# A change to a kernel

A Trainium2 kernel in raw Bass. Each change is traced through the code before it is run; then its result is given, and at the end why.

## The inputs

From the reference program:

~~~python
D_MODEL = 1024
BATCH = 1
SEQ = 256
DEPTH = 2
HEAD_DIM = 64
ROPE_DIM = HEAD_DIM // 4
ROPE_THETA = 500000.0
Q_BLOCK = 128
FOX_HEADS = D_MODEL // (2 * HEAD_DIM)
NSA_HEADS = D_MODEL // (2 * HEAD_DIM)
NSA_KV_GROUPS = 2
NSA_HPG = NSA_HEADS // NSA_KV_GROUPS
CMP_BLOCK = 32
CMP_STRIDE = 16
CMP_HIDDEN = 2 * HEAD_DIM
SLC_BLOCK = 64
SLC_TOPK = 16
WINDOW = 512
DIFF_HEADS = D_MODEL // (2 * HEAD_DIM)
MEM_TOKENS = 256
MEM_HEADS = 4
D_FF = 256 * math.ceil(8 * D_MODEL / 3 / 256)
N_EVEN = (DEPTH + 1) // 2
N_ODD = DEPTH // 2
RMS_EPS = 1e-6
FOX_W = FOX_HEADS * HEAD_DIM
NSA_W = NSA_HEADS * HEAD_DIM
NSA_KV_W = NSA_KV_GROUPS * HEAD_DIM
EVEN_SPLITS = (FOX_W, FOX_W, FOX_W, FOX_HEADS, NSA_W) + (NSA_KV_W,) * 6 + (3 * NSA_HEADS,)
EVEN_IN = sum(EVEN_SPLITS)
MIX_W = FOX_W + NSA_W
DIFF_QK_W = DIFF_HEADS * 2 * HEAD_DIM
DIFF_V_W = DIFF_HEADS * 2 * HEAD_DIM
ODD_IN = 2 * DIFF_QK_W + DIFF_V_W
MEM_W = MEM_HEADS * HEAD_DIM
GRID_W = 64
EPS = 1e-6
NA_HEADS = 8
def setup_inputs(seed=0):
    out = dict(first_inputs(seed))
    for name, value in second_inputs(seed + 1).items():
        if name != "x":
            out[name + "_2"] = value
    return out
def setup_inputs(seed=0):
    import zlib
    import numpy as np
    out = dict(_drawn_inputs(seed))
    spreads = {}
    factors = {'ev_cmp_pos_k': 8.0,
     'ev_cmp_pos_v': 3.152,
     'od_subln_g': 4.622,
     'ffn1_norm_2': 4.678,
     'na_q_norm_2': 8.0,
     'na_k_norm_2': 8.0,
     'na_rpb_2': 26.411,
     'gla_gf_bias_2': 55.808,
     'gla_gb_bias_2': 57.512,
     'gla_out_norm_2': 7.679,
     'mla_cq_norm_2': 8.0,
     'mla_ckv_norm_2': 6.295,
     'mla_q_norm_2': 8.0,
     'mla_k_norm_2': 8.0,
     'ffn2_norm_2': 4.799,
     'gla_gf_up_2': 8.0,
     'gla_gb_up_2': 8.0}
    for name, (base, spread) in spreads.items():
        noise = np.random.default_rng([zlib.crc32(name.encode()), seed]).standard_normal(out[name].shape)
        drawn = base * np.exp(spread * noise) if base else spread * noise
        out[name] = __import__('jax').numpy.asarray(drawn.astype(out[name].dtype))
    for name, factor in factors.items():
        out[name] = (out[name] * factor).astype(out[name].dtype)
    return out
~~~

## The kernel

This version passes the check below. Parts that the changes do not touch are left out, as marked.

~~~python
import itertools
import math
from collections import namedtuple
from contextlib import ExitStack
import numpy as np
import concourse.bass as bass
from concourse import mybir
F32 = mybir.dt.float32
F32R = mybir.dt.float32r
BF16 = mybir.dt.bfloat16
I32 = mybir.dt.int32
ALU = mybir.AluOpType
ACT = mybir.ActivationFunctionType
AX = mybir.AxisListType
P = 128
T = 256
TT = T // P
D = 1024
KD = D // P
# ... lines 20 to 28 left out
NC = (T - CMP_BLOCK) // CMP_STRIDE + 1
D_FF = 2816
# ... lines 31 to 43 left out
GRID_W = 64
NA_H = 8
# ... lines 46 to 68 left out
TBL_W = TBL_HI - TBL_LO
SLOT = 2048
RAW_SLOTS = 6
# ... lines 72 to 77 stand in the diff
    p = np.arange(P)
    t = np.arange(T)
    parts = {}
# ... lines 81 to 102 left out
    half = MLA_ROPE // 2
# ... lines 104 to 115 left out
        arrays.append(np.concatenate(cols, axis=1))
# ... lines 117 to 152 left out
    def up(self, k=1):
        self.n += k
        return self.sem, k
    def now(self):
        return self.sem, self.n
Marks = namedtuple("Marks", "pe act dve pool")
Norm = namedtuple("Norm", "turn split rest")
class Bank:
# ... lines 161 to 164 left out
        self.drained = start
# ... lines 166 to 169 left out
    def drained(self, mark):
# ... lines 171 to 185 left out
class Unit:
    def __init__(self, shape, parts, split=True):
        self.shape, self.parts, self.split = shape, parts, split
        self.used = self.landed = None
        self.whole = self.own = False
# ... lines 191 to 196 stand in the diff
    units = []
    nk = W.shape[0] // P
    for c, n in chunks:
# ... lines 200 to 202 left out
        for k0 in range(0, nk, kk):
# ... lines 204 to 206 left out
def memory_units(wk, wv):
    units = []
    for k0 in range(0, KD, KD // 2):
        src = [w[k0 * P:(k0 + KD // 2) * P, :].rearrange("(k p) n -> p k n", p=P) for w in (wk, wv)]
        units.append(Unit((KD // 2, 2 * MEM_H * HD), lambda v, src=src: [
            (v[:, :, 0:MEM_H * HD], src[0]), (v[:, :, MEM_H * HD:2 * MEM_H * HD], src[1])]))
# ... lines 213 to 234 stand in the diff
            later = memory_units(a["ca_wk"][1], a["ca_wv"][1])
            units += memory_units(a["ca_wk"][0], a["ca_wv"][0]) + later[0:1]
            for m in "kv":
# ... lines 238 to 241 left out
        else:
            units += gemm_units(a["od_w_in"][0], DIFF_CHUNKS)
            units += half_units(a["od_w_out"][0], 0) + half_units(a["od_w_out"][0], KD // 2)
        units += gemm_units(a["ca_wq"][l], chunked(MEM_H * HD))
# ... lines 246 to 256 stand in the diff
        units += gates[1][:half] + gemm_units(a["mla_w_uq_2"][l], MLA_CHUNKS) + gates[1][half:]
# ... lines 258 to 265 stand in the diff
        place = {"next": -(-nc.sbuf_base // 32) * 32}
        def sb(name, shape, dt=F32, over=None):
            size = -(-int(np.prod(shape[1:])) * (2 if dt is BF16 else 4) // 32) * 32
# ... lines 269 to 279 left out
        h_hi = sb("h_hi", [P, KD, T], F32R)
        h_lo = sb("h_lo", [P, KD, T], F32R)
        hT2 = sb("hT2", [P, KD, T])
        o_buf = sb("o_buf", [P, TT, D])
        early = sb("early", [P, a["early"].shape[1]], over=("o_buf", 0))
        sq = sb("sq", [P, TT, D])
        z = sb("z", [P, TT, ZC["gates"]])
        FF_N = 2 * TT * FF_CHUNK
        ff_hid = sb("ff_hid", [P, 2, TT, FF_CHUNK], over=("z", 0))
        ff_silu = sb("ff_silu", [P, 2, TT, FF_CHUNK], over=("z", FF_N))
# ... lines 290 to 292 left out
        qT = sb("qT", [P, KD, T])
        kT = sb("kT", [P, KD, T])
        cq_hi = sb("cq_hi", [P, 2, T], F32R, over=("z", 768))
        cq_lo = sb("cq_lo", [P, 2, T], F32R, over=("z", ZC["gates"] + 768))
        y_hi = sb("y_hi", [P, KD // 2, T], F32R, over=("hT2", 0))
# ... lines 298 to 303 stand in the diff
        gain = sb("gain", [P, TT, D])
        oT_hi = sb("oT_hi", [P, KD // 2, T], F32R, over=("o_buf", D))
        oT_lo = sb("oT_lo", [P, KD // 2, T], F32R)
# ... lines 307 to 314 left out
        up = sb("up", [GLA_RANK + 1, 2, T])
# ... lines 316 to 327 left out
        pe_did = signal("pe_did")
        act_did = signal("act_did")
        dve_did = signal("dve_did")
# ... lines 331 to 334 left out
        more_landed = signal("more_landed")
        late_landed = signal("late_landed")
        gain_landed = [signal(f"gain_landed{i}") for i in range(4)]
# ... lines 338 to 344 stand in the diff
            u.slot, u.before = n % HI_SLOTS, rounds[n - HI_SLOTS] if n >= HI_SLOTS else None
        banks = [Bank(ctx.enter_context(nc.psum_tensor(f"bank{i}", [P, 512], F32)), dve_did.now()) for i in range(8)]
        turn = {"evac": 0, "gain": 0, "taken": 0, "loaded": 0, "parted": 0,
                "normed": [pool_did.now()] * TT, "under way": iter(()), "gentle": False, "steps": 0, "lag": LAG}
        own_units = [u for u in units if u.own]
        block = ctx.enter_context(nc.Block())
        def C(name, shape=None, rows_=P):
# ... lines 352 to 354 left out
        ident = C("ident")
# ... lines 356 to 363 left out
        def fill(n=1):
            while n > 0 and fillers:
                if next(fillers[0], None) is None:
                    fillers.pop(0)
                    continue
                n -= 1
                turn["steps"] += 1
# ... lines 371 to 385 stand in the diff
            u.asked = turn["steps"]
        def part(i, pieces=1):
            u = split_units[i]
            n = u.shape[0] * u.shape[1]
            hi = own_hi[:, 0:n] if u.own else w_hi[:, u.slot, 0:n]
            u.hi = hi.rearrange("p (a b) -> p a b", a=u.shape[0])
            raw_, lo_ = (v.rearrange("p a b -> p (a b)") for v in (u.raw, u.lo))
            def low(cs, rounded):
# ... lines 394 to 399 stand in the diff
                u.pieces.append((cs.stop, u.parted))
            behind = None
            for p0 in range(0, n, n // pieces):
                cs = slice(p0, p0 + n // pieces)
                @block.scalar
                def _(act):
                    act.wait_ge(*u.landed)
# ... lines 407 to 411 left out
                    elif u.before is not None:
                        act.wait_ge(*u.before.used)
                    act.copy(hi[:, cs], raw_[:, cs]).then_inc(*act_did.up())
# ... lines 415 to 422 left out
                yield True
        def load_first(n):
            for _ in range(n):
# ... lines 426 to 436 stand in the diff
                return True
            if u.before.used is None:
# ... lines 439 to 445 left out
                turn["loaded"] += 1
        def prepare_steps(pieces=1):
# ... lines 448 to 454 stand in the diff
                    pass
        def trickle(n=1):
# ... lines 457 to 460 left out
        def take(ahead=True, pieces=1):
# ... lines 462 to 474 left out
        def to_T(nblk, src, dst, width=P, scale=None, group=2, dst_lo=None, ready=None, fills=0, after=None,
                 times=None):
# ... lines 477 to 481 left out
        def to_T_steps(groups, nblk, src, dst, width=P, scale=None, group=2, dst_lo=None, ready=None, after=None,
                       times=None):
            before = marks() if after is None else after
            for b0 in range(0, nblk, group):
# ... lines 486 to 525 left out
                def _(act):
# ... lines 527 to 533 left out
                    elif scale is None:
                        act.copy(dst(b0, n), ps).then_inc(*act_did.up())
# ... lines 536 to 545 left out
                def _(dve):
                    dve.wait_ge(*act_did.now())
                    if scale is None:
                        dve.tensor_tensor(dst_lo(b0, n), ps, dst(b0, n).bitcast(F32),
                                          ALU.subtract).then_inc(*dve_did.up())
                    else:
                        for b in range(n):
                            dve.scalar_tensor_tensor(dst_lo(b0 + b, 1), ps[:, b:b + 1, :], scale(b0 + b),
                                                     dst(b0 + b, 1).bitcast(F32), ALU.mult,
                                                     ALU.subtract).then_inc(*dve_did.up())
# ... lines 556 to 562 left out
        def unit_steps(h, k0, u, nk, c, n, pair, there, evac, at=None):
# ... lines 564 to 566 left out
        def tile_steps(tt, h, k0, u, nk, c, n, pair, there, evac, at=None):
# ... lines 568 to 571 left out
            for ka in range(0, kk, step):
                last = ka + step == kk
                @block.tensor
                def _(pe):
                    if there is not None and (ka == 0 or there(k0 + ka + step) is not there(k0 + ka)):
                        turned = there(k0 + ka + step)
# ... lines 578 to 601 left out
        def gemm_steps(h, nk, chunks, evac, ready, by_block=False):
            if isinstance(ready, Marks):
                ready = Ready([ready], nk)
            for c, n in chunks:
                pair = [next_bank() for _ in range(TT)]
# ... lines 607 to 634 left out
        def gemm_by_tile(h, nk, chunks, evac, ready):
            whole = []
            for at, (c, n) in enumerate(chunks):
                pair = banks[4 + 2 * at:6 + 2 * at]
# ... lines 639 to 646 left out
        def gemm(h, nk, chunks, evac, ready=None):
# ... lines 648 to 685 left out
            def _(dve):
                if squared is not None:
                    dve.wait_ge(*squared)
                dve.wait_ge(*dve_did.now())
                dve.tensor_scalar(dst, dst, scale, eps, ALU.mult, ALU.add).then_inc(*dve_did.up())
            @block.gpsimd
            def _(pool):
                pool.wait_ge(*dve_did.now())
                pool.tensor_tensor(dst, dst, C("minus_half")[:, 0:n], ALU.pow).then_inc(*pool_did.up())
# ... lines 695 to 731 left out
        def scale_heads(dst, src, r, heads):
            w = src.shape[3]
            def part(eng, tt):
                return eng.tensor_tensor(dst[:, tt], src[:, tt],
                                         r[:, tt * heads:(tt + 1) * heads].unsqueeze(2).broadcast_to([P, heads, w]),
                                         ALU.mult)
# ... lines 738 to 755 left out
        def attention(groups, pT, after=None, plan=None):
# ... lines 757 to 766 left out
            def scores(i):
# ... lines 768 to 772 left out
                def _(pe):
# ... lines 774 to 784 left out
                    for tt in range(TT):
                        pairs = [g["qk"](j, tt) for j in range(2)]
                        for m in range(len(pairs[0])):
                            for j in range(2):
                                l, r = pairs[j][m]
                                mm = pe.matmul(tile(i, j, tt), l, r, start=(m == 0 and (tt == 0 or not masked)),
# ... lines 791 to 795 left out
                    if masked:
                        for j in range(2):
                            w = g["mask"].shape[2]
                            mm = pe.matmul(diagonal(i, j) if w == P else view(i, j)[:, :, 0:w], bf_ident[:, :], g["mask"],
# ... lines 800 to 872 left out
            def normed(i):
# ... lines 874 to 876 left out
                sums, recip = js[:, 8:12], js[:, 12:16]
# ... lines 878 to 900 left out
            def turned(i):
# ... lines 902 to 904 left out
                for j in range(2):
                    bank = next_bank()
                    @block.tensor
                    def _(pe):
                        pe.wait_ge(*bank.drained)
                        pe.wait_ge(*s["normed"][j])
# ... lines 911 to 916 left out
            def copied(i):
# ... lines 918 to 920 left out
                def _(act):
                    act.wait_ge(*s["turned"][0])
                    act.copy(pT[0:kw, 0, 0:w], s["tbanks"][0].t[0:kw, 0:w]).then_inc(*act_did.up())
                s["tbanks"][0].drained = act_did.now()
                @block.vector
                def _(dve):
                    dve.wait_ge(*s["turned"][1])
                    dve.tensor_copy(pT[0:kw, 1, 0:w], s["tbanks"][1].t[0:kw, 0:w]).then_inc(*dve_did.up())
                s["tbanks"][1].drained = dve_did.now()
            def summed(i):
                g, s = groups[i], st[i]
                kw = g["kw"]
                first = g.get("first", True)
# ... lines 934 to 970 left out
                if g["by"] == "rows":
                    @block.scalar
                    def _(act):
                        act.wait_ge(*full)
                        act.copy(g["out"], bank.t[:, 0:TT * P].rearrange("p (t w) -> p t w", t=TT)).then_inc(*act_did.up())
                    bank.drained = act_did.now()
                    return
                hi, lo = g["out"]
                w = T if g["by"] == "halves" else 2 * T
                @block.scalar
                def _(act):
                    act.wait_ge(*full)
                    act.copy(hi, bank.t[:, 0:w]).then_inc(*act_did.up())
                @block.vector
                def _(dve):
                    dve.wait_ge(*act_did.now())
                    dve.tensor_tensor(lo, bank.t[:, 0:w], hi.bitcast(F32), ALU.subtract).then_inc(*dve_did.up())
# ... lines 988 to 991 left out
            def begin(i):
# ... lines 993 to 1024 left out
        def ffn(ready, r, finish, following=None):
            before = marks()
            NF = D_FF // FF_CHUNK
# ... lines 1028 to 1033 stand in the diff
                def _(pe):
                    if k0 == 0:
                        for tt in tiles:
                            pe.wait_ge(*pair[c % 2][tt].drained)
                    pe.wait_ge(*u.parted)
# ... lines 1039 to 1050 left out
            def hidden(c, tiles=range(TT)):
                full = pe_did.now()
                for tt in tiles:
                    bank = pair[c % 2][tt]
                    @block.scalar
                    def _(act):
                        act.wait_ge(*full)
                        if c >= 2:
                            act.wait_ge(*hid_done[(c - 2, tt)])
                        elif c == 0:
                            act.wait_ge(*before.dve)
                            act.wait_ge(*turn["normed"][tt])
# ... lines 1063 to 1065 left out
                    def _(dve):
                        dve.wait_ge(*act_did.now())
                        dve.wait_ge(*turn["normed"][tt])
                        if c >= 2:
                            dve.wait_ge(*turned[c - 2])
# ... lines 1071 to 1080 stand in the diff
                            m = pe.transpose(bank.t[:, (b * TT + tt) * P:(b * TT + tt + 1) * P],
                                             ff_hid[:, c % 2, tt, b * P:(b + 1) * P], ident)
                    m.then_inc(*pe_did.up())
# ... lines 1084 to 1086 left out
                def _(act):
                    act.wait_ge(*turned[c])
                    if c >= 2:
                        act.wait_ge(*down_done[c - 2])
                    act.copy(ff_hi[:, c % 2, :, :], ps).then_inc(*act_did.up())
                @block.vector
                def _(dve):
                    dve.wait_ge(*act_did.now())
                    dve.tensor_tensor(ff_lo[:, c % 2, :, :], ps, ff_hi[:, c % 2, :, :].bitcast(F32),
                                      ALU.subtract).then_inc(*dve_did.up())
                split[c] = bank.drained = dve_did.now()
            def down(c, u, blocks=range(KB)):
                @block.tensor
                def _(pe):
# ... lines 1101 to 1103 left out
                    pe.wait_ge(*split[c])
                    pe.wait_ge(*u.parted)
                    for b in blocks:
                        for tt in range(TT):
                            ts_ = slice(tt * P, (tt + 1) * P)
                            for half in range(2):
                                m = three_products(pe, acc[tt * 2 + half].t[:, :], ff_hi[:, c % 2, b, ts_],
                                                   ff_lo[:, c % 2, b, ts_], u, b, slice(half * 512, (half + 1) * 512),
                                                   c == 0 and b == 0, c == NF - 1 and b == KB - 1)
                    m.then_inc(*pe_did.up())
# ... lines 1114 to 1119 stand in the diff
                def _(pe):
                    pe.wait_ge(*split[NF - 1])
                    pe.wait_ge(*u.parted)
# ... lines 1123 to 1130 left out
            first = [take(ahead=False), take(ahead=False)]
            for tt in range(TT):
                gate_up(0, first[0], 0, [tt])
                if tt == 0:
                    ready.later(banks[4:8])
# ... lines 1136 to 1156 stand in the diff
                    for done in [last_down(u, tt, half) for half in range(2)]:
                        finish(*done)
                return None
# ... lines 1160 to 1180 left out
        def add_half(tt, c, n, bank, full):
            @block.vector
            def _(dve):
                dve.wait_ge(*full)
                dve.wait_ge(*squares_read["x"])
                xs = x[:, tt, c:c + n]
                dve.scalar_tensor_tensor(xs, bank.t[:, :], 0.5, xs, ALU.mult, ALU.add).then_inc(*dve_did.up())
# ... lines 1188 to 1190 left out
        def begin_norm(src, col, r):
# ... lines 1192 to 1208 left out
            def split_half(tt, half, full, at_):
                ts_ = slice(tt * P, (tt + 1) * P)
                for q in (2 * half, 2 * half + 1):
# ... lines 1212 to 1220 left out
                    def _(dve):
                        dve.wait_ge(*act_did.now())
                        for b in range(2):
                            dve.scalar_tensor_tensor(h_lo[:, k0 + b, ts_], bank.t[:, b * P:(b + 1) * P], gains[b],
                                                     h_hi[:, k0 + b, ts_].bitcast(F32), ALU.mult,
                                                     ALU.subtract).then_inc(*dve_did.up())
# ... lines 1227 to 1238 left out
            first = {}
            def turn_first():
                first["full"], first["at"] = turn_tile(0, banks[0:4])
# ... lines 1242 to 1271 left out
        def load_gain(src):
# ... lines 1273 to 1275 left out
            def _(sp):
                sp.wait_ge(*gain_used[g])
                sp.dma_start(gain[:, g, :], src.partition_broadcast(P)).then_inc(*gain_landed[g].up(16))
# ... lines 1279 to 1281 left out
        class Sublayer:
# ... lines 1283 to 1285 left out
            def leave(self, tt, c, n, bank, full):
# ... lines 1287 to 1304 left out
                def end():
# ... lines 1306 to 1309 left out
            def summed(self, tt):
                @block.vector
                def _(dve):
                    dve.wait_ge(*self.squared)
                    dve.scalar_tensor_tensor(stat[:, 60 + tt:61 + tt], stat[:, 56 + tt:57 + tt], EPS,
                                             stat[:, 58 + tt:59 + tt], ALU.add, ALU.add).then_inc(*dve_did.up())
                @block.gpsimd
                def _(pool):
                    pool.wait_ge(*dve_did.now())
                    pool.tensor_tensor(stat[:, 60 + tt:61 + tt], stat[:, 60 + tt:61 + tt], C("minus_half")[:, 0:1],
                                       ALU.pow).then_inc(*pool_did.up())
                self.powered[tt] = pool_did.now()
            def multiply(self, tt, c, bank, squared):
                gv, landed, _ = self.gain
# ... lines 1324 to 1344 left out
        def blocks_of(hi, lo, n, first=0):
# ... lines 1346 to 1358 left out
        def _(sp):
            sp.dma_start(x[:, 0, :], a["x"][0, 0:P, :]).then_inc(*const_landed.up(16))
        landed = const_landed.now()
        load_first(1)
        @block.sync
        def _(sp):
            sp.dma_start(x[:, 1, :], a["x"][0, P:T, :]).then_inc(*second_landed.up(16))
# ... lines 1366 to 1368 left out
        def _(sp):
            sp.dma_start(const[:, FIRST:CONST_N], a["const"][:, FIRST:CONST_N]).then_inc(*more_landed.up(16))
        load_first(2)
        @block.sync
        def _(sp):
            sp.dma_start(early[:, :], a["early"]).then_inc(*late_landed.up(16))
            for at_, m in ((0, "k"), (HD, "k"), (2 * HD, "v")):
                sp.dma_start(w2_kv[:, at_:at_ + HD], a[f"ev_cmp_w2_{m}"][0]).then_inc(*late_landed.up(16))
            sp.dma_start(gate[:, :, :], a["mem"][0].rearrange("(t p) d -> p t d", p=P)).then_inc(*late_landed.up(16))
# ... lines 1378 to 1389 left out
        def _(dve):
            dve.wait_ge(*landed)
        @block.gpsimd
        def _(pool):
            pool.memset(rs[:, :], 1.0).then_inc(*pool_did.up())
        @block.scalar
        def _(act):
            act.wait_ge(*pool_did.now())
            act.activation(small[:, 0:1], rs[:, 31:32], ACT.Copy, scale=1.0).then_inc(*act_did.up())
            act.wait_ge(*landed)
        @block.gpsimd
        def _(pool):
            pool.wait_ge(*landed)
        bank = next_bank()
        @block.tensor
        def _(pe):
            pe.wait_ge(*landed)
            for tile in range(2):
                m = pe.transpose(bank.t[:, tile * P:(tile + 1) * P], rows[:, tile, :], ident)
            m.then_inc(*pe_did.up())
        full = pe_did.now()
# ... lines 1411 to 1419 left out
        bank.drained = dve_did.now()
        @block.scalar
        def _(act):
            act.wait_ge(*bank.drained)
        def rotate(v, heads, half, cos, sin, work=sq, before=None):
            x1, x2 = v[:, :, :, 0:half], v[:, :, :, half:2 * half]
            shape = [P, TT, heads, half]
# ... lines 1427 to 1470 left out
        def _(dve):
            dve.tensor_copy(bf_ident[:, :], ident).then_inc(*dve_did.up())
# ... lines 1473 to 1483 left out
            def _(dve):
                dve.wait_ge(*more_landed.now())
                dve.tensor_copy(bf_causal[:, :], causal[:, 0:P]).then_inc(*dve_did.up())
                dve.tensor_copy(bf_short[:, 0:TT * NC], C("cmp")).then_inc(*dve_did.up())
# ... lines 1488 to 1494 left out
        hi = float(np.float32(6.28125))
# ... lines 1496 to 1552 left out
        def memory_multiply(l, k0, at):
# ... lines 1554 to 1557 left out
            def keep(tt, c, n, bank, full):
                r = rs[:, 28 + tt:29 + tt]
                @block.scalar
                def _(act):
                    act.wait_ge(*full)
                    act.wait_ge(*mem_marks["normed"])
                    act.activation(memory_kv[l][:, tt, :], bank.t[:, 0:n], ACT.Copy, scale=r).then_inc(*act_did.up())
# ... lines 1565 to 1577 left out
        def out_steps(acc, h, k0, ready, leave=None):
# ... lines 1579 to 1586 left out
        def half_of_o(k0, after, scale=None):
# ... lines 1588 to 1592 left out
        def even_mixer(post_gain):
# ... lines 1594 to 1610 left out
                def _(dve):
                    dve.wait_ge(*logged)
                    for m in range(3):
                        dve.tensor_copy(lf3[:, :, 32 * m:32 * m + FOX_H], lfs).then_inc(*dve_did.up())
# ... lines 1615 to 1696 left out
            def compress():
# ... lines 1698 to 1707 left out
                for m, name in enumerate(("kc", "vc")):
                    for g in range(2):
                        bank = next_bank()
                        @block.tensor
                        def _(pe):
# ... lines 1713 to 1719 left out
                            for tt in range(TT):
                                src = z[:, tt, EV[name] + g * HD:EV[name] + (g + 1) * HD]
                                mm = pe.matmul(bank.t[HD:P, 0:T], src, C("shift", (TT,))[:, tt, :],
# ... lines 1723 to 1725 left out
                        def _(dve):
                            dve.wait_ge(*pe_did.now())
                            dve.tensor_copy(wins[m][:, g, :], bank.t[:, 0:T]).then_inc(*dve_did.up())
# ... lines 1729 to 1732 left out
                for m in range(2):
# ... lines 1734 to 1736 left out
                    def _(pe):
# ... lines 1738 to 1741 left out
                        for l in range(NL):
                            mm = pe.matmul(bank.t[:, 0:3 * NC].rearrange("p (g c) -> p g c", g=3), cw1.raw[:, l, :],
# ... lines 1744 to 1749 left out
                    def _(dve):
                        dve.wait_ge(*before.pool)
                        dve.wait_ge(*pe_did.now())
                        dve.tensor_copy(pos_h, bank.t[:, 2 * NC:2 * NC + 1]).then_inc(*dve_did.up())
# ... lines 1754 to 1760 left out
                    def _(act):
                        act.wait_ge(*positioned)
                        act.activation(hidden, bank.t[:, 0:2 * NC], ACT.Gelu_apprx_tanh,
                                       bias=sq[:, 0, 64 + m:65 + m]).then_inc(*act_did.up())
# ... lines 1765 to 1944 left out
                def _(dve):
                    dve.wait_ge(*squared)
                    for tt in range(TT):
                        dve.tensor_reduce(r[:, tt * HH:(tt + 1) * HH], v[:, tt], AX.X, ALU.add).then_inc(*dve_did.up())
# ... lines 1949 to 1976 left out
            first_half = out_steps(acc, h_in, 0, there["half"])
# ... lines 1978 to 2028 left out
                    def _(dve):
                        dve.wait_ge(*pe_did.now())
                        dve.tensor_scalar(qT[:, 0:PAIRS, ts_], ps, HD ** -0.5, None, ALU.mult).then_inc(*dve_did.up())
# ... lines 2032 to 2034 left out
                    def _(act):
                        act.wait_ge(*pe_did.now())
                        act.activation(qT[:, 0:PAIRS, ts_], ps, ACT.Copy, scale=HD ** -0.5).then_inc(*act_did.up())
# ... lines 2038 to 2102 left out
                    def _(act):
                        act.wait_ge(*full)
                        act.copy(pT_of(tt, j), bank.t[:, :]).then_inc(*act_did.up())
# ... lines 2106 to 2108 left out
                def _(dve):
                    dve.wait_ge(*full)
                    dve.tensor_copy(pT_of(tt, j), bank.t[:, :]).then_inc(*dve_did.up())
# ... lines 2112 to 2129 left out
                def _(act):
                    act.wait_ge(*pe_did.now())
                    act.copy(h_hi[:, 0:PAIRS, ts_], ps).then_inc(*act_did.up())
                @block.vector
                def _(dve):
                    dve.wait_ge(*act_did.now())
                    dve.tensor_tensor(h_lo[:, 0:PAIRS, ts_], ps, h_hi[:, 0:PAIRS, ts_].bitcast(F32),
                                      ALU.subtract).then_inc(*dve_did.up())
# ... lines 2138 to 2253 left out
            def _(pool):
                pool.wait_ge(*got)
                for tt in range(TT):
                    pool.tensor_tensor(bias_h[s][:, tt, :], bias_h[s][:, tt, :], C("na"), ALU.add).then_inc(
                        *pool_did.up())
# ... lines 2259 to 2261 left out
            def _(act):
                act.wait_ge(*after.pe)
                act.wait_ge(*after.act)
                act.wait_ge(*after.dve)
                act.activation(dst, src, ACT.Silu).then_inc(*act_did.up())
        gate_there, gate_used, mixed, last = {}, {}, {}, {}
        def start_gates(before, chunks=chunked(D)):
# ... lines 2269 to 2292 left out
                def _(pool):
                    pool.wait_ge(*dve_did.now())
                    pool.wait_ge(*mixed[(tt, c)])
                    pool.tensor_tensor(sum_, sum_, mine, ALU.add).then_inc(*pool_did.up())
# ... lines 2297 to 2462 left out
            def _(act):
                act.wait_ge(*pe_did.now())
                act.wait_ge(*before.dve)
                act.activation(dec, bank.t[:, 0:16], ACT.Exp).then_inc(*act_did.up())
# ... lines 2467 to 2641 left out
            def _(act):
                act.wait_ge(*summed.pe)
                act.wait_ge(*summed.dve)
                for tt in range(TT):
                    act.activation(squares[:, tt], ov[:, tt], ACT.Square).then_inc(*act_did.up())
# ... lines 2647 to 2965 left out
~~~

## The check

Each version is built for the chip and then run in the instruction-level simulator with its race detector on. The run must end, and the outputs must be finite and agree with the reference within bounds. A version can fail by a data race, a semaphore race, a deadlock, NaN or inf, wrong values, a read of memory that it has not written, or a refusal by the build. The simulator fills memory that was never written with NaN and refuses most reads of bytes that still belong to an earlier tile.

## Change 1, to the kernel above

~~~diff
--- before.py
+++ after.py
@@ -72,6 +72,7 @@
 HI_SLOTS = 3
 LAG = 1
 FF_CHUNK = 256
+FAST_PAIRS = (4, 8)
 PIECES = 4
 GLA_FILLS = (4, 8, 12, 4)
 def constants():
@@ -191,6 +192,10 @@
         self.opened = self.before = None
         self.at = self.asked = 0
         self.pieces = []
+        self.slot_before = self.place = None
+        self.pieces_n = 1
+        self.last_sum = None
+        self.summed = True
     def parted_upto(self, k):
         return next(mark for end, mark in self.pieces if end >= k * self.shape[1])
 def gemm_units(W, chunks):
@@ -213,22 +218,51 @@
     return units
 def half_units(W, k0):
     return gemm_units(W[k0 * P:(k0 + KD // 2) * P, :], chunked(D))
+Seven = namedtuple("Seven", "b11 b12 b21 b22 t1 t2 t3 t4")
 def ffn_units(wg, wu, wd):
-    units = []
     chunks = wd.shape[0] // FF_CHUNK
-    for c in range(chunks + 1):
-        if c < chunks:
-            for k0 in range(0, KD, KD // 2):
-                src = [w[k0 * P:(k0 + KD // 2) * P, c * FF_CHUNK:(c + 1) * FF_CHUNK].rearrange(
-                    "(k p) n -> p k n", p=P) for w in (wg, wu)]
-                units.append(Unit((KD // 2, 2 * FF_CHUNK), lambda v, src=src: [
-                    (v[:, :, 0:FF_CHUNK], src[0]), (v[:, :, FF_CHUNK:2 * FF_CHUNK], src[1])]))
-        if c >= 1:
-            src = wd[(c - 1) * FF_CHUNK:c * FF_CHUNK, :].rearrange("(k p) n -> p k n", p=P)
-            units.append(Unit((FF_CHUNK // P, D), lambda v, src=src: [(v, src)]))
-    return units
+    def gate_up(c, k0):
+        src = [w[k0 * P:(k0 + KD // 2) * P, c * FF_CHUNK:(c + 1) * FF_CHUNK].rearrange(
+            "(k p) n -> p k n", p=P) for w in (wg, wu)]
+        return Unit((KD // 2, 2 * FF_CHUNK), lambda v: [
+            (v[:, :, 0:FF_CHUNK], src[0]), (v[:, :, FF_CHUNK:2 * FF_CHUNK], src[1])])
+    def down(c):
+        src = wd[c * FF_CHUNK:(c + 1) * FF_CHUNK, :].rearrange("(k p) n -> p k n", p=P)
+        return Unit((FF_CHUNK // P, D), lambda v: [(v, src)])
+    loads, takes, sevens, owed, c = [], [], {}, [], 0
+    while c < chunks:
+        if c in FAST_PAIRS:
+            b11, b21, b12, b22 = [gate_up(c + m, k0) for m in range(2) for k0 in (0, KD // 2)]
+            t1, t2, t3, t4 = [Unit(b11.shape, None) for _ in range(4)]
+            for u in (b11, b21, b22, t1, t2, t3, t4):
+                u.summed, u.pieces_n = False, 2
+            sevens[c] = Seven(b11, b12, b21, b22, t1, t2, t3, t4)
+            before = down(c - 1)
+            loads += [b11, b12, b22, b21, before]
+            takes += [b11, t1, t2, b21, before, t3, t4, b22]
+            owed = [c, c + 1]
+            c += 2
+            continue
+        both = [gate_up(c, 0), gate_up(c, KD // 2)]
+        both += [down(m) for m in owed]
+        loads += both
+        takes += both
+        owed = [] if c + 1 in FAST_PAIRS else [c]
+        c += 1
+    both = [down(m) for m in owed]
+    return loads + both, takes + both, sevens
 def weight_stream(a):
-    units = []
+    loads, takes, sevens, units = [], [], [], []
+    def flush():
+        loads.extend(units)
+        takes.extend(units)
+        units.clear()
+    def feed_forward(*w):
+        flush()
+        first, second, third = ffn_units(*w)
+        loads.extend(first)
+        takes.extend(second)
+        sevens.append(third)
     for l in range(DEPTH):
         if l % 2 == 0:
             units += gemm_units(a["ev_w_in"][0], FOX_CHUNKS + NSA_CHUNKS)
@@ -246,11 +280,11 @@
         units[-1].own = True
         src = a["ca_wo"][l].rearrange("(k p) n -> p k n", p=P)
         units.append(Unit((MEM_H * HD // P, D), lambda v, src=src: [(v, src)]))
-        units += ffn_units(a["ffn_wg"][l], a["ffn_wu"][l], a["ffn_wd"][l])
+        feed_forward(a["ffn_wg"][l], a["ffn_wu"][l], a["ffn_wd"][l])
     for l in range(DEPTH):
         w_in = a["w_in_2"][l]
         gates = [gemm_units(w_in, [(ZC["gates"] + i * D + c, n) for c, n in chunked(D)]) for i in range(3)]
-        units += ffn_units(a["ffn1_w1_2"][l], a["ffn1_w3_2"][l], a["ffn1_w2_2"][l])
+        feed_forward(a["ffn1_w1_2"][l], a["ffn1_w3_2"][l], a["ffn1_w2_2"][l])
         units += gemm_units(w_in, IN_CHUNKS)
         units += gates[0] + gemm_units(a["w_br_na_2"][l], chunked(D))
         half = len(gates[1]) // 2
@@ -258,8 +292,8 @@
         units += gemm_units(a["mla_w_ukv_2"][l], chunked(MLA_H * (MLA_NOPE + MLA_V)))
         units += gemm_units(a["w_br_gla_2"][l], chunked(D)) + gates[2] + gemm_units(a["w_br_mla_2"][l], chunked(D))
         units += half_units(a["w_out_2"][l], 0) + half_units(a["w_out_2"][l], KD // 2)
-        units += ffn_units(a["ffn2_w1_2"][l], a["ffn2_w3_2"][l], a["ffn2_w2_2"][l])
-    return units
+        feed_forward(a["ffn2_w1_2"][l], a["ffn2_w3_2"][l], a["ffn2_w2_2"][l])
+    return loads, takes, sevens
 def program(nc, a, const_where, col_of, out):
     ctx = ExitStack()
     with ctx:
@@ -298,6 +332,14 @@
         y_lo = sb("y_lo", [P, KD // 2, T], F32R, over=("hT2", KD // 2 * T))
         own_hi = sb("own_hi", [P, SLOT], F32R, over=("hT2", 0))
         tmp = sb("tmp", [P, TT, D])
+        hn = sb("hn", [P, KD, T], over=("tmp", 0))
+        extra = [sb(f"extra_{name}", [P, SLOT], over=(name, 0)) for name in ("hT2", "o_buf", "tmp")]
+        extra_lo = [sb(f"extra_lo_{name}", [P, SLOT], F32R, over=(name, 0)) for name in ("hT2", "o_buf", "tmp")]
+        mixed_hi = sb("mixed_hi", [P, 7, KD // 2, P], F32R, over=("qT", 0))
+        mixed_raw = sb("mixed_raw", [P, 4, KD // 2, P], over=("z", 4 * FF_N))
+        mixed_lo = sb("mixed_lo", [P, 6, KD // 2, P], F32R, over=("z", 4 * FF_N))
+        mixed_last = sb("mixed_last", [P, KD // 2, P], F32R, over=("kT", KD * T - KD // 2 * P))
+        parts_of = sb("parts_of", [P, 4, 2 * FF_CHUNK], over=("sq", 0))
         raw = sb("raw", [P, RAW_SLOTS, SLOT])
         w_lo = sb("w_lo", [P, RAW_SLOTS, SLOT], F32R, over=("raw", 0))
         w_hi = sb("w_hi", [P, HI_SLOTS, SLOT], F32R)
@@ -338,7 +380,9 @@
         slot_landed = [signal(f"slot_landed{i}") for i in range(RAW_SLOTS)]
         out_landed = signal("out_landed")
         misc_landed = signal("misc_landed")
-        units = weight_stream(a)
+        loads, units, sevens = weight_stream(a)
+        for n, u in enumerate(loads):
+            u.place, u.slot_before = n % RAW_SLOTS, loads[n - RAW_SLOTS] if n >= RAW_SLOTS else None
         split_units = [u for u in units if u.split]
         rounds = [u for u in split_units if not u.own]
         for n, u in enumerate(rounds):
@@ -371,15 +415,15 @@
                 if turn["gentle"]:
                     trickle()
         def load(i):
-            u = units[i]
+            u = loads[i]
             n = u.shape[0] * u.shape[1]
-            slot = i % RAW_SLOTS
+            slot = u.place
             u.raw = raw[:, slot, 0:n].rearrange("p (a b) -> p a b", a=u.shape[0])
             u.lo = w_lo[:, slot, 0:n].rearrange("p (a b) -> p a b", a=u.shape[0])
             @block.sync
             def _(sp):
-                if i >= RAW_SLOTS:
-                    sp.wait_ge(*units[i - RAW_SLOTS].used)
+                if u.slot_before is not None:
+                    sp.wait_ge(*u.slot_before.used)
                 for dst, src in u.parts(u.raw):
                     sp.dma_start(dst, src).then_inc(*slot_landed[slot].up(16))
             u.landed = slot_landed[slot].now()
@@ -394,6 +438,8 @@
                 @block.vector
                 def _(dve):
                     dve.wait_ge(*rounded)
+                    if u.last_sum is not None:
+                        dve.wait_ge(*u.last_sum)
                     dve.tensor_tensor(lo_[:, cs], raw_[:, cs], hi[:, cs].bitcast(F32), ALU.subtract).then_inc(
                         *dve_did.up())
                 u.parted = dve_did.now()
@@ -426,11 +472,13 @@
                 load(turn["loaded"])
                 turn["loaded"] += 1
         def slot_free(n):
-            return n < len(units) and (n < RAW_SLOTS or units[n - RAW_SLOTS].used is not None)
+            return n < len(loads) and (loads[n].slot_before is None or loads[n].slot_before.used is not None)
         def may_part(n):
             if n >= len(split_units) or split_units[n].landed is None:
                 return False
             u = split_units[n]
+            if not u.summed:
+                return False
             if u.own:
                 return u.opened is not None
             if u.before is None:
@@ -448,7 +496,7 @@
             load_more()
             while may_part(turn["parted"]):
                 turn["parted"] += 1
-                yield from part(turn["parted"] - 1, pieces)
+                yield from part(turn["parted"] - 1, max(pieces, split_units[turn["parted"] - 1].pieces_n))
         def prepare(pieces=1):
             for steps in (turn["under way"], prepare_steps(pieces)):
                 for _ in steps:
@@ -1028,6 +1076,7 @@
             KB = FF_CHUNK // P
             pair = [banks[0:2], banks[2:4]]
             acc = banks[4:8]
+            seven = sevens.pop(0)
             hid_done, turned, split, down_done = {}, {}, {}, {}
             def gate_up(c, u, k0, tiles=range(TT)):
                 @block.tensor
@@ -1071,10 +1120,13 @@
                         dve.scalar_tensor_tensor(ff_hid[:, c % 2, tt, :], bank.t[:, FF_CHUNK:2 * FF_CHUNK], r(tt),
                                                  ff_silu[:, c % 2, tt, :], ALU.mult, ALU.mult).then_inc(*dve_did.up())
                     hid_done[(c, tt)] = bank.drained = dve_did.now()
-            def transposes(c):
-                bank = pair[c % 2][0]
+            def transposes(c, named=None):
+                bank = named or pair[c % 2][0]
                 @block.tensor
                 def _(pe):
+                    if named is not None:
+                        pe.wait_ge(*bank.drained)
+                        pe.wait_ge(*hid_done[(c, 0)])
                     pe.wait_ge(*hid_done[(c, 1)])
                     for b in range(KB):
                         for tt in range(TT):
@@ -1114,6 +1166,179 @@
                 down_done[c] = pe_did.now()
                 if blocks[-1] == KB - 1:
                     u.used = down_done[c]
+            mixing = {}
+            def token_scales():
+                bank = banks[7]
+                @block.tensor
+                def _(pe):
+                    pe.wait_ge(*bank.drained)
+                    for tt in range(TT):
+                        pe.wait_ge(*turn["normed"][tt])
+                        m = pe.matmul(bank.t[:, tt * P:(tt + 1) * P], r(tt).broadcast_to([P, P]), ident,
+                                      start=True, stop=True)
+                    m.then_inc(*pe_did.up())
+                spread = pe_did.now()
+                @block.vector
+                def _(dve):
+                    dve.wait_ge(*before.pe)
+                    dve.wait_ge(*before.act)
+                    dve.wait_ge(*before.pool)
+                    dve.tensor_tensor(hn[:, :, :], h_hi[:, :, :].bitcast(F32), h_lo[:, :, :].bitcast(F32),
+                                      ALU.add).then_inc(*dve_did.up())
+                    dve.wait_ge(*spread)
+                    dve.wait_ge(*dve_did.now())
+                    dve.tensor_tensor(hn[:, :, :], hn[:, :, :],
+                                      bank.t[:, 0:T].unsqueeze(1).broadcast_to([P, KD, T]),
+                                      ALU.mult).then_inc(*dve_did.up())
+                bank.drained = mixing["scaled"] = dve_did.now()
+            def quarter(tt, half):
+                return hn[:, half * (KD // 2):(half + 1) * (KD // 2), tt * P:(tt + 1) * P]
+            def mix_tokens():
+                s1, s2, s3, s4 = (mixed_raw[:, m, :, :] for m in range(4))
+                @block.vector
+                def _(dve):
+                    dve.wait_ge(*mixing["scaled"])
+                    dve.tensor_tensor(s1, quarter(1, 0), quarter(1, 1), ALU.add).then_inc(*dve_did.up())
+                    dve.tensor_tensor(s3, quarter(0, 0), quarter(1, 0), ALU.subtract).then_inc(*dve_did.up())
+                    dve.wait_ge(*dve_did.now())
+                    dve.tensor_tensor(s2, s1, quarter(0, 0), ALU.subtract).then_inc(*dve_did.up())
+                    dve.wait_ge(*dve_did.now())
+                    dve.tensor_tensor(s4, quarter(0, 1), s2, ALU.subtract).then_inc(*dve_did.up())
+                sums = dve_did.now()
+                @block.scalar
+                def _(act):
+                    act.wait_ge(*before.pe)
+                    act.wait_ge(*before.dve)
+                    act.wait_ge(*before.pool)
+                    act.wait_ge(*mixing["scaled"])
+                    act.copy(mixed_hi[:, 4:6, :, :].rearrange("p a b n -> p (a b) n"),
+                             hn[:, :, 0:P]).then_inc(*act_did.up())
+                    act.copy(mixed_hi[:, 6, :, :], quarter(1, 1)).then_inc(*act_did.up())
+                    act.wait_ge(*sums)
+                    act.copy(mixed_hi[:, 0:4, :, :], mixed_raw[:, :, :, :]).then_inc(*act_did.up())
+                mixing["rounded"] = act_did.now()
+            def split_tokens():
+                @block.vector
+                def _(dve):
+                    dve.wait_ge(*mixing["rounded"])
+                    dve.tensor_tensor(mixed_lo[:, 4:6, :, :].rearrange("p a b n -> p (a b) n"), hn[:, :, 0:P],
+                                      mixed_hi[:, 4:6, :, :].rearrange("p a b n -> p (a b) n").bitcast(F32),
+                                      ALU.subtract).then_inc(*dve_did.up())
+                    dve.tensor_tensor(mixed_last[:, :, :], quarter(1, 1), mixed_hi[:, 6, :, :].bitcast(F32),
+                                      ALU.subtract).then_inc(*dve_did.up())
+                    dve.tensor_tensor(mixed_lo[:, 0:4, :, :], mixed_raw[:, :, :, :],
+                                      mixed_hi[:, 0:4, :, :].bitcast(F32), ALU.subtract).then_inc(*dve_did.up())
+                mixing["split"] = dve_did.now()
+            def place_sums(g):
+                for u, m in ((g.t1, 0), (g.t2, 1), (g.t4, 2)):
+                    u.raw, u.lo = (v[:, :].rearrange("p (a b) -> p a b", a=u.shape[0]) for v in (extra[m], extra_lo[m]))
+                g.t3.raw, g.t3.lo = g.b12.raw, g.b12.lo
+            def weight_sum(u, one, other, op, *landed):
+                @block.vector
+                def _(dve):
+                    for mark in landed:
+                        dve.wait_ge(*mark)
+                    dve.tensor_tensor(u.raw, one.raw, other.raw, op).then_inc(*dve_did.up())
+                u.landed = dve_did.now()
+            def first_sum(g):
+                place_sums(g)
+                weight_sum(g.t1, g.b12, g.b11, ALU.subtract, g.b12.landed, g.b11.landed,
+                           mixing["split"], mixing.get("multiplied", before.pe))
+                g.t1.summed = True
+            def middle_sums(g):
+                weight_sum(g.t3, g.b22, g.b12, ALU.subtract, g.b22.landed)
+                weight_sum(g.t2, g.t3, g.b11, ALU.add, g.t3.landed)
+                for u in (g.b11, g.b22, g.t3):
+                    u.summed, u.last_sum = True, dve_did.now()
+                g.t1.last_sum = dve_did.now()
+            def last_sum(g):
+                weight_sum(g.t4, g.b21, g.t2, ALU.subtract, g.b21.landed, g.t2.landed)
+                for u in (g.b21, g.t2, g.t4):
+                    u.summed, u.last_sum = True, dve_did.now()
+            MIXED = {"s1": 0, "s2": 1, "s3": 2, "s4": 3, "a11": 4, "a12": 5, "a22": 6}
+            def product(name, u, bank, waits, first=True):
+                m = MIXED[name]
+                lo = mixed_last[:, :, :] if m == 6 else mixed_lo[:, m, :, :]
+                @block.tensor
+                def _(pe):
+                    pe.wait_ge(*mixing["split"])
+                    for mark in waits:
+                        pe.wait_ge(*mark)
+                    pe.wait_ge(*u.parted)
+                    for k in range(KD // 2):
+                        hi, low = mixed_hi[:, m, k, :], lo[:, k, :]
+                        begin, end = first and k == 0, k == KD // 2 - 1
+                        pe.matmul(bank.t[:, :], hi, u.hi[:, k, :], start=begin, stop=False, skip_group_check=True)
+                        pe.matmul(bank.t[:, :], hi, u.lo[:, k, :], start=False, stop=False, skip_group_check=True)
+                        mm = pe.matmul(bank.t[:, :], low, u.hi[:, k, :], start=False, stop=end, skip_group_check=True)
+                    mm.then_inc(*pe_did.up())
+                u.used = pe_did.now()
+            def keep(m, bank):
+                @block.scalar
+                def _(act):
+                    act.wait_ge(*pe_did.now())
+                    act.wait_ge(*before.dve)
+                    if mixing.get("taken", {}).get(m) is not None:
+                        act.wait_ge(*mixing["taken"][m])
+                    act.copy(parts_of[:, m, :], bank.t[:, :]).then_inc(*act_did.up())
+                return act_did.now()
+            def joined(c, tt, m, into, kept, bank, full):
+                out_, part_ = parts_of[:, into, :], parts_of[:, m, :]
+                @block.vector
+                def _(dve):
+                    dve.wait_ge(*kept)
+                    dve.wait_ge(*full)
+                    dve.tensor_tensor(out_, part_, bank.t[:, :], ALU.add).then_inc(*dve_did.up())
+                sums = dve_did.now()
+                @block.scalar
+                def _(act):
+                    act.wait_ge(*sums)
+                    act.wait_ge(*hid_done[(c - 2, tt)])
+                    act.activation(ff_silu[:, c % 2, tt, :], out_[:, 0:FF_CHUNK], ACT.Silu).then_inc(*act_did.up())
+                active = act_did.now()
+                def multiply():
+                    @block.vector
+                    def _(dve):
+                        dve.wait_ge(*active)
+                        dve.wait_ge(*turned[c - 2])
+                        dve.tensor_tensor(ff_hid[:, c % 2, tt, :], out_[:, FF_CHUNK:2 * FF_CHUNK],
+                                          ff_silu[:, c % 2, tt, :], ALU.mult).then_inc(*dve_did.up())
+                    hid_done[(c, tt)] = dve_did.now()
+                    mixing.setdefault("taken", {})[into] = dve_did.now()
+                return sums, multiply
+            def fast_pair(c, g):
+                (a_, f_), (e_, d_) = pair[c % 2], pair[(c + 1) % 2]
+                take()
+                product("a11", g.b11, a_, [a_.drained])
+                s1 = keep(0, a_)
+                take()
+                product("s1", g.t1, d_, [d_.drained])
+                fifth = pe_did.now()
+                transposes(c - 1)
+                take()
+                product("s2", g.t2, a_, [s1], False)
+                s16 = keep(1, a_)
+                take()
+                product("a12", g.b21, f_, [f_.drained])
+                f_.drained, multiply = joined(c, 0, 0, 0, s1, f_, pe_did.now())
+                down(c - 1, take())
+                multiply()
+                take()
+                product("s3", g.t3, a_, [s16], False)
+                g.b12.used = g.t3.used
+                s167 = keep(2, a_)
+                a_.drained = s167
+                fifth_read, multiply = joined(c + 1, 1, 2, 3, s167, d_, fifth)
+                take()
+                product("a22", g.t4, e_, [e_.drained])
+                multiply()
+                e_.drained, multiply = joined(c, 1, 2, 2, s167, e_, pe_did.now())
+                take()
+                product("s4", g.b22, d_, [fifth_read], False)
+                multiply()
+                d_.drained, multiply = joined(c + 1, 0, 1, 1, s16, d_, pe_did.now())
+                multiply()
+                mixing["multiplied"] = pe_did.now()
             def last_down(u, tt, half):
                 bank, ts_ = acc[tt * 2 + half], slice(tt * P, (tt + 1) * P)
                 @block.tensor
@@ -1136,21 +1361,41 @@
                     prepare()
                 gate_up(0, first[1], KD // 2, [tt])
                 hidden(0, [tt])
-            for c in range(1, NF + 1):
-                if c < NF:
-                    gate_up(c, take(), 0)
-                if 1 <= c < NF:
-                    transposes(c - 1)
-                if c < NF:
-                    gate_up(c, take(), KD // 2)
-                    hidden(c)
+            c = 1
+            while c < NF:
+                if c in FAST_PAIRS:
+                    fast_pair(c, seven[c])
+                    c += 2
+                    continue
+                follows = c - 2 in FAST_PAIRS
+                g = seven.get(c + 1)
+                gate_up(c, take(), 0)
+                if c == 1:
+                    token_scales()
+                if g is not None:
+                    first_sum(g)
+                transposes(c - 2 if follows else c - 1, pair[(c + 1) % 2][1] if follows else None)
+                if c == 2:
+                    mix_tokens()
+                if g is not None:
+                    middle_sums(g)
+                gate_up(c, take(), KD // 2)
+                if g is not None:
+                    last_sum(g)
+                hidden(c)
+                if c == 2:
+                    split_tokens()
+                if follows:
+                    transposes(c - 1, pair[(c + 1) % 2][0])
+                    down(c - 2, take())
                 if c == NF - 1:
                     u = take()
                     down(c - 1, u, range(KB // 2))
                     transposes(c)
                     down(c - 1, u, range(KB // 2, KB))
-                elif c < NF:
+                else:
                     down(c - 1, take())
+                c += 1
             if following is None:
                 u = take(pieces=PIECES)
                 for tt in range(TT):
~~~

### Trace

1. The diff in order.
 - `FAST_PAIRS = (4, 8)`; `Unit` gains `slot_before`, `place`, `pieces_n`, `last_sum`, `summed`.
 - `ffn_units` returns a load order, a take order and a `Seven` per pair; `weight_stream` joins them.
 - New overlays: `hn` (tmp), `extra`/`extra_lo` (hT2, o_buf, tmp), `mixed_hi` (qT), `mixed_raw`/`mixed_lo` (z), `mixed_last` (kT), `parts_of` (sq).
 - `load`, `slot_free`, `may_part` and `part` follow `loads`, `summed`, `last_sum`.
 - `transposes` takes a named bank. New steps scale tokens through bank 7, form sums and run seven products in banks 0 to 3.
 - The chunk loop becomes a `while`.

2. Algebra. With A split by token tile and K half, s1=A21+A22, s2=s1-A11, s3=A11-A21, s4=A12-s2. The weights give t1=b12-b11, t3=b22-b12, t2=t3+b11, t4=b21-t2. The comprehension yields (c,0),(c,4),(c+1,0),(c+1,4), unpacked as `b11, b21, b12, b22`, which is right. Bank `a_` runs a11·b11, then +s2·t2, then +s3·t3. C11 = kept 0 + a12·b21. C22 = kept 2 + s1·t1. C21 = kept 2 + a22·t4, whose sign is right because t4 is negated. C12 = kept 1 + (s1·t1 + s4·b22). All four are correct.

3. Take order. Pair 4 takes b11, t1, t2, b21, d3, t3, t4, b22; `fast_pair` consumes exactly that. At c=6 the list is gu, gu, d4, d5, and the loop takes gate, gate, `down(c - 2)`, `down(c - 1)`. At c=10 it is gu, gu, d8, d9, then d10 at the tail. The orders agree.

4. Raw slots. Number loads from c=3: gu30=0, gu31=1, d2=2, b11=3, b12=4, b22=5, b21=6, d3=7. With six slots, 3, 4 and 5 reuse gu20, gu21 and d1, all used by the end of c=2. Load 6 reuses gu30, used before the second take of c=3, and `last_sum` follows that take. Load 10 (d4) waits `b12.used = t3.used`; load 11 (d5) waits b22, consumed last in the pair; gu60 and gu61 are loads 8 and 9, not behind them. For pair 8, b12 and b22 reuse d4 and d5, both used in c=6. Could a `landed` still be None at the sums? That depends on `take` reaching `load_more()`; the body of `take` is left out. The printed order leaves each slot free in time.

5. Raw overwritten by lo. `w_lo` lies over `raw`, so could b11's low part destroy operands of t2? `middle_sums` sets `u.last_sum` for b11, b22 and t3 after t2, and the new `dve.wait_ge(*u.last_sum)` precedes the subtraction. For b21 and t2 it is set after t4. `may_part` returns False until `summed`. This holds.

6. Slot deadlock among hi buffers. Three slots: b11 follows gu30, t1 gu31, t2 d2, b21 b11, d3 t1, t3 t2, t4 b21, b22 d3. Every predecessor is consumed before its successor's take. No cycle appears.

7. Overlay bounds. qT holds 8·256=2048 floats; `mixed_hi` holds 7·4·128=3584, so it runs 1536 floats into kT if adjacent. kT is the next `sb`, and 8192 bytes is a multiple of 32. `mixed_last` begins at 2048-512=1536 in kT: exactly abutting. In z, `mixed_raw` covers floats 4096 to 6144 and `mixed_lo` 4096 to 7168. `ZC["gates"]` is left out, so z's end is not checked. hn, extra and parts_of each need 2048 floats; their hosts have 2048.

8. Token scaling. `r(tt).broadcast_to([P, P])` against `ident` gives out[m,n]=r[n], spread over partitions, as `hn` needs. Bank 7 is awaited through `bank.drained`. The second `start=True` clears bits but not data, as the Trainium skill's PSUM page says, so the first half survives. Does DVE read `h_lo` without a wait on its own write? That engine has already waited for `hidden(0)`'s activations, which follow matmuls over the split h. It closes. The second DVE instruction waits `dve_did.now()` before reading hn.

9. Mixed operands. `s1` and `s3` are waited before s2, and s2 before s4. ACT copies wait `before.pe`, `before.dve`, `before.pool` and `mixing["scaled"]`, and the copy of `mixed_raw` also waits `sums`. `split_tokens` waits `rounded`; its lo 0:4 overwrite is elementwise over raw, and lo 4:6 lies beyond raw. `first_sum` waits `mixing["split"]`, so extra over tmp cannot clobber hn early. For pair 8 it waits `mixing["multiplied"]`, covering PE's use of the previous extras.

10. Banks in pair 4: `a_`,`f_` are 0,1 and `e_`,`d_` are 2,3. Each continued accumulation waits a reader: s2·t2 waits s1, s3·t3 waits s16, s4·b22 waits `fifth_read`. Bits stay set because no other group starts in those banks meanwhile; `transposes(3)` uses bank 2, and `e_.drained` then names its split before t4's product. Each join has one PSUM input, within the VectorE limit.

11. `parts_of` reuse. In pair 8, `keep` waits `taken[m]` for 0, 1, 2. Part 3 is rewritten by DVE, which had waited `active` in pair 4 after ACT read it. In-place part 2 is read for C22 earlier, and before the in-place add DVE has waited `active`, which follows that sum.

12. Following chunk. At c=6 `transposes(4, pair[1][1])` waits drained and both hid_done marks, so `turned[4]` exists before `hidden(6)`. `transposes(5, pair[1][0])` comes later and `down(4)`, `down(5)` follow. ff_hi slot 0 waits `down_done[2]`, slot 1 `down_done[3]`. At c=7, bank 2 and bank 3 carry the two split marks as drained. At c=8 `hid_done` (6,tt) and (7,tt) exist for the silu waits.

13. Foreign users of borrowed buffers. The borrowed qT, kT, z, tmp, o_buf, hT2 and sq are fenced against work issued before ffn by `before`. A prefetch into one of them during a feed-forward would sit in left-out lines; none is printed.

14. Weighing. No fault follows from the printed lines. The riskiest access is the low part written over raw weights that the sums still read; `dve.wait_ge(*u.last_sum)` with `summed` closes it. Residual risk lies in the unseen `take`, z's width and unseen prefetches. The forecast is a pass.

Verdict before the run: it passes the check (chance of passing: 69 in 100).

### Result

The version passed the check. It also gave the right result on a Trainium2 chip.

## Why change 1 passed

A near version failed with a data race:

~~~text
RaceCondition: Single-core race (core 0)
READ(ff_hid_58) without proper synchronization with prior op WRITE(ff_hid_58) which is DVE instruction #507, but this READ is only synchronized with DVE instructions through #506.
Prior Instruction I-5977 : DVE TensorTensor wait:S[pe_did]>=195 out=[dt.float32@ff_hid_58_set+512:[[1024, 128], [1, 256]]] in=[dt.float32@parts_of_82_set+768:[[2048, 128], [1, 256]], dt.float32@ff_silu_59_set+512:[[1024, 128], [1, 256]]] op=AluOpType.mult  update:S[dve_did]++1
[cut]
~~~

From that version to this one:

~~~diff
--- before.py
+++ after.py
@@ -1127,4 +1127,5 @@
                     if named is not None:
                         pe.wait_ge(*bank.drained)
+                        pe.wait_ge(*hid_done[(c, 0)])
                     pe.wait_ge(*hid_done[(c, 1)])
                     for b in range(KB):
~~~

The fragile place is the transposes of a pair's second chunk. `hidden` finishes tile 0 before tile 1, so waiting on `hid_done[(c, 1)]` alone covers both. `fast_pair` reverses that for chunk c+1: `joined(c + 1, 1, 2, 3, ...)` multiplies first, and `joined(c + 1, 0, 1, 1, ...)` multiplies last of all. The rule, from the code: a wait on an earlier DVE mark does not cover a later DVE write.

The near version lacks only `pe.wait_ge(*hid_done[(c, 0)])`. Its message names a DVE multiply writing `ff_hid` at offset 512 (slot 1, tile 0) from `parts_of` at 768 (part 1, second half): the product for tile 0 of the second chunk. The unsynchronised reader is likely `transposes(c - 1, pair[(c + 1) % 2][0])` in the following chunk. "through #506" fits `d_.drained`, the sum just before that multiply, which the preceding transposes on `pair[(c + 1) % 2][1]` await. The bank waits and `hid_done[(c, 1)]` all name earlier DVE work. With the added line PE waits for the tile's own multiply.

The trace in hindsight. The forecast was right. Step 12 comes nearest: it notes that `transposes(4, pair[1][1])` waits "drained and both hid_done marks". It does not say why both matter; chunk 4 finishes tile 0 first, so it is chunk 5, whose tile 1 finishes before tile 0, that needs the second wait. Step 14 named the low part written over raw weights, which the `last_sum` wait guards, as the riskiest access instead; the near version failed elsewhere. Steps 4, 7 and 13 left doubts on unprinted lines (`take`, the width of z, prefetches into borrowed buffers); the passing run and the right result on the chip found no fault there.

To carry over. When a change reorders which tile of a chunk is finished last, check each consumer that waits on one tile's mark as a stand-in for all of them, and compare that mark with the actual last write on the producing engine.
